# A change to a kernel

A Trainium2 kernel in Tile for eight cores. Each change is traced through the code before it is run; then its result is given, and at the end why.

## The inputs

From the reference program:

~~~python
D_MODEL = 2048
BATCH = 1
SEQ = 256
DEPTH = 2
N_META = 16
ATTN_HEADS = 16
ATTN_HEAD_DIM = 64
ATTN_WIDTH = ATTN_HEADS * ATTN_HEAD_DIM
Q_BLOCK = 128
CONV_WIDTH = D_MODEL - ATTN_WIDTH
CONV_K = 3
PROJ_WIDTH = 3 * ATTN_WIDTH + ATTN_HEADS + 3 * CONV_WIDTH
S5_GROUP = 16
S5_GROUPS = D_MODEL // S5_GROUP
S5_STATE = 64
S5_MIN_DECAY = 1e-4
S5_DT_MIN = 1e-3
S5_DT_MAX = 1e-1
FFN_HIDDEN = int(math.ceil(8 * D_MODEL / 3 / 256) * 256)
NORM_EPS = 1e-6
N_EVEN = (DEPTH + 1) // 2
N_ODD = DEPTH // 2
kernel_name = "fox_shortconv_s5_hybrid_trunk"
~~~

The reference program's inputs, by name, type and shape, before any split over the cores:

~~~text
x: bfloat16 [1, 256, 2048]
meta_tokens: bfloat16 [16, 2048]
norm_g: bfloat16 [2, 4, 2048]
ab_w_in: bfloat16 [1, 2048, 6160]
ab_b_f: bfloat16 [1, 16]
ab_conv_w: bfloat16 [1, 3, 1024]
ab_conv_b: bfloat16 [1, 1024]
ab_w_o: bfloat16 [1, 2048, 2048]
s5_a_re: bfloat16 [1, 128, 64]
s5_a_im: bfloat16 [1, 128, 64]
s5_log_step: bfloat16 [1, 128]
s5_b_re: bfloat16 [1, 128, 64, 16]
s5_b_im: bfloat16 [1, 128, 64, 16]
s5_c_re: bfloat16 [1, 128, 16, 64]
s5_c_im: bfloat16 [1, 128, 16, 64]
s5_d: bfloat16 [1, 2048]
s5_w_glu1: bfloat16 [1, 2048, 2048]
s5_w_glu2: bfloat16 [1, 2048, 2048]
ffn_w_gate: bfloat16 [2, 2048, 5632]
ffn_w_up: bfloat16 [2, 2048, 5632]
ffn_w_down: bfloat16 [2, 5632, 2048]
~~~

## The kernel

This version passes the check below. Parts that the changes do not touch are left out, as marked.

~~~python
import numpy as np
from concourse import mybir, bass
from concourse.masks import make_identity
AF = mybir.ActivationFunctionType
ALU = mybir.AluOpType
AX = mybir.AxisListType
BF = mybir.dt.bfloat16
F32 = mybir.dt.float32
AXES = ("core_a", "core_b", "hbm")
L = 272
LR = 256
NCH = 34
LNEXP = "natural_log_exp_and_others"
EPS = 1e-6
def input_shard_spec():
    ax = AXES
    return {
# ... lines 18 to 29 left out
        "s5_w_glu1": (None, None, ax),
        "s5_w_glu2": (None, None, ax),
        "ffn_w_gate": (None, None, ax),
        "ffn_w_up": (None, None, ax),
# ... lines 34 to 52 stand in the diff
    GROUP = [list(range(8))]
    out = outs[0]
    def tt(eng, o, a, b, op):
        return eng.tensor_tensor(out=o, in0=a, in1=b, op=op)
    def mul(eng, o, a, b):
        return tt(eng, o, a, b, ALU.mult)
    def add(eng, o, a, b):
        return tt(eng, o, a, b, ALU.add)
    def sub(eng, o, a, b):
        return tt(eng, o, a, b, ALU.subtract)
    def ts(eng, o, a, s1, op0, s2=None, op1=None):
        if op1 is None:
            return eng.tensor_scalar(out=o, in0=a, scalar1=s1, scalar2=None, op0=op0)
        return eng.tensor_scalar(out=o, in0=a, scalar1=s1, scalar2=s2, op0=op0, op1=op1)
    def stt(o, a, s, b, op0, op1):
        return V.scalar_tensor_tensor(out=o, in0=a, scalar=s, in1=b, op0=op0, op1=op1)
    def act(o, a, f, **kw):
        return S.activation(out=o, in_=a, func=f, **kw)
    import contextlib
    stack = contextlib.ExitStack()
    with stack:
        cp = stack.enter_context(tc.sbuf_pool(name="const", bufs=1))
        wp = stack.enter_context(tc.sbuf_pool(name="wts", bufs=1))
# ... lines 76 to 83 stand in the diff
            return ap_.tile(shape or [128, L], dt, name=name, tag="f1", bufs=14)
        def hb(name, shape=None, dt=BF):
            return ap_.tile(shape or [128, L], dt, name=name, tag="hb", bufs=8)
        def c1(name, shape, dt=F32):
            return ap_.tile(shape, dt, name=name, tag="c1", bufs=6)
        pp = stack.enter_context(tc.psum_pool(name="ps", bufs=1))
        def acc(name, dt=F32):
# ... lines 91 to 119 stand in the diff
        colb = {"q": 0, "k": 1024, "v": 2048, "gc": 3072 + 16 + 1024, "xc": 3072 + 16 + 2048, "gb": 3072 + 16}
        slot = {"q": (0, 0), "k": (0, 1), "v": (1, 0), "gc": (1, 1), "xc": (2, 0), "gb": (2, 1)}
        def load_in(n):
# ... lines 123 to 141 stand in the diff
        SY.dma_start(out=s5ab[8:16, :], in_=ins["s5_a_im"][0].rearrange("(q r) p -> q (r p)", r=2))
        lsb = cp.tile([128, 8], BF, name="lsb")
        lsv = ins["s5_log_step"].rearrange("o (q r) -> r o q", r=2)
        for r in range(2):
            SY.dma_start(out=lsb[64 * r:64 * r + 64, :], in_=lsv[r].broadcast_to([64, 8]))
        bw = cp.tile([128, 2, 8, 16], BF, name="bw")
        for ri, n in enumerate(("s5_b_re", "s5_b_im")):
            bv = ins[n][0].rearrange("(q r) p h -> r p q h", r=2)
            for r in range(2):
                SY.dma_start(out=bw[64 * r:64 * r + 64, ri], in_=bv[r])
        cw_in = cp.tile([128, 2, 2, 64], BF, name="cw_in")
        for ri, n in enumerate(("s5_c_re", "s5_c_im")):
            SY.dma_start(out=cw_in[:, ri], in_=ins[n][0].rearrange("(t g) h p -> (g h) t p", t=2))
# ... lines 155 to 180 stand in the diff
        invd = cp.tile([8, 128], F32, name="invd")
        V.memset(invd[:], 1.0 / 2048.0)
        onesb = cp.tile([128, 1], BF, name="onesb")
# ... lines 184 to 188 left out
        epsc = cp.tile([128, 1], F32, name="epsc")
        V.memset(epsc[:], EPS)
        ones1 = f1("ones1", [2, L])
        V.memset(ones1[:], 1.0)
        hpi = cp.tile([128, 1], F32, name="hpi")
        V.memset(hpi[:], float(np.pi / 2))
# ... lines 195 to 241 stand in the diff
        ts(V, zf[:], zf[:], bfc[:], ALU.add)
        az = f1("az", [2, L])
        act(az[:], zf[:], AF.Abs)
        act(az[:], az[:], AF.Exp, scale=-1.0)
        act(az[:], az[:], AF.Ln, bias=1.0)
        mnz = f1("mnz", [2, L])
        ts(V, mnz[:], zf[:], 0.0, ALU.min)
# ... lines 249 to 312 stand in the diff
        stt(cv[:], zc[:, 2:L + 2], cwf[:, 2:3], cv[:], ALU.mult, ALU.add)
        mul(V, cv[:], cv[:], r0b[:])
# ... lines 315 to 328 stand in the diff
        agS = [ap_.tile([24, L], F32, name=f"agS{i}") for i in range(5)]
# ... lines 330 to 339 stand in the diff
            st = pp.tile([1, 512], F32, name=name, tag="ms", bufs=2)
            for i, s in enumerate(srcs):
                T.matmul(st[0:1, 0:n], lhsT=onesb[:], rhs=s, start=(i == 0), stop=(i == len(srcs) - 1))
            sb = f1("stsb", [1, L])
            V.tensor_copy(out=sb[0:1, 0:n], in_=st[0:1, 0:n])
            return sb
        def bcast_sum(ag, n, name):
            ps = pp.tile([128, 512], F32, name=name, tag="ms", bufs=2)
            T.matmul(ps[:, 0:n], lhsT=invd[:], rhs=ag[0:8, 0:n], start=True, stop=True)
            return ps
        def ag_send(cc, dst, src, sem, pat, **sizes):
            return cc.remote_dma_broadcast_einops(dst, src, remote_sem=sem, repeat=pat, sizes=sizes or None)
        def mixer_out(cc, sems, mps, n, base, agm, agsA, agsB, gi, base_u, hown, pre, extra=None):
# ... lines 353 to 358 left out
            i0 = ag_send(cc, agm[:, :, 0, 0:n], mgg[:, 0, 0:n], sems[0], "R p f -> S p R f")
            sb = colsum([msq[:, t, 0:n] for t in range(2)], n, pre + "cs")
            i1 = ag_send(cc, agsA[0:8, 0:n], sb[0:1, 0:n], sems[1], "R p f -> S (R p) f")
            i2 = ag_send(cc, agm[:, :, 1, 0:n], mgg[:, 1, 0:n], sems[2], "R p f -> S p R f")
            for t in range(2):
                act(mg[:, t, 0:n], mps[t], AF.Copy, scale=Go[:, 4 * gi + 1, t:t + 1])
            if extra:
# ... lines 366 to 383 stand in the diff
            add(V, h1[:, :, 0:n], h1[:, :, 0:n], hown)
            hsq = f1(pre + "hsq", [128, 2, L], BF)
            act(hsq[:, :, 0:n], h1[:, :, 0:n], AF.Square)
            sb2 = colsum([hsq[:, t, 0:n] for t in range(2)], n, pre + "cs2")
            i3 = ag_send(cc, agsB[0:8, 0:n], sb2[0:1, 0:n], sems[3], "R p f -> S (R p) f")
            cc.wait_inc(sems[3], i3, acquire=[agsB[0:8, 0:n]])
# ... lines 390 to 392 left out
            r2 = rstd_from(rp2[:, 0:n], n, "r2")
            return u2, h1, r2, shh
        KORD = [2 * r + t for t in range(2) for r in range(8)]
        def ffn_hidden(cc, sems, u2, r2, n, wgu, agH, pre, extra=None):
            incs = []
            S.preload_act_table_set("silu_and_others")
            def mm(ps, c0, k):
                T.matmul(ps[:, 0:n], lhsT=wgu[:, k, c0:c0 + 128], rhs=u2[:, k, 0:n], start=(k == 0), stop=(k == 15))
            def finish(t, gp, up):
                if t < 5:
                    m, ga, ua, rr = 128, gp[:, 0:n], up[:, 0:n], r2[:, 0:n]
                else:
                    m, ga, ua, rr = 64, gp[0:64, 0:n], gp[64:128, 0:n], r2[64:128, 0:n]
                g1 = f1("g1")
                u1 = f1("u1")
                mul(V, g1[:m, 0:n], ga, r2[:m, 0:n])
                act(g1[:m, 0:n], g1[:m, 0:n], AF.Silu)
                mul(V, u1[:m, 0:n], ua, rr)
                hd = hb("hd")
                mul(V, hd[:m, 0:n], g1[:m, 0:n], u1[:m, 0:n])
                if t < 5:
                    dst = agH[:, 8 * t:8 * t + 8, 0:n]
                    incs.append((ag_send(cc, dst, hd[:, 0:n], sems[t], "R p f -> S p R f"), dst))
                else:
                    dst = agH[:, 40:44, 0:n]
                    incs.append((ag_send(cc, dst, hd[:64, 0:n], sems[t], "R (a p) f -> S (R p) a f", a=4), dst))
            head = [(acc(pre + "g"), acc(pre + "u")) for _ in range(2)]
            for k in KORD:
                for t in range(2):
                    mm(head[t][0], 128 * t, k)
                    mm(head[t][1], 768 + 128 * t, k)
            for t in range(2):
                finish(t, *head[t])
            if extra:
                extra()
            for t in range(2, 6):
                gp = acc(pre + "g")
                up = acc(pre + "u") if t < 5 else None
                for k in KORD:
                    mm(gp, 128 * t, k)
                if t < 5:
# ... lines 434 to 443 stand in the diff
            ab = cp.tile([128, 2, 8], F32, name="ab")
            V.tensor_copy(out=ab[:].rearrange("p a b -> p (a b)"), in_=abp[:, 0:16])
            lam = t("lam")
            ts(V, lam[:], ab[:, 0], -1e-4, ALU.min)
            dl = t("dl")
            act(dl[:], lsb[:], AF.Exp)
            x1, ang = t("x1"), t("ang")
            mul(V, x1[:], lam[:], dl[:])
            mul(V, ang[:], ab[:, 1], dl[:])
            em, po, mk = t("em"), t("po"), t("mk")
            act(em[:], x1[:], AF.Exp)
            ts(V, em[:], em[:], -1.0, ALU.add)
            xs = t("xs")
            ts(V, xs[:], x1[:], -0.4, ALU.max)
            ts(V, po[:], xs[:], 1.0 / 8, ALU.mult, 1.0, ALU.add)
            for d in (7, 6, 5, 4, 3, 2):
                mul(V, po[:], po[:], xs[:])
                ts(V, po[:], po[:], 1.0 / d, ALU.mult, 1.0, ALU.add)
            mul(V, po[:], po[:], xs[:])
            ts(V, mk[:], x1[:], -0.35, ALU.is_ge)
            sub(V, po[:], po[:], em[:])
            mul(V, po[:], po[:], mk[:])
            add(V, em[:], em[:], po[:])
            mag = t("mag")
            ts(V, mag[:], em[:], 1.0, ALU.add)
            kq = t("kq")
            rg = t("rg")
            MAGIC = 12582912.0
            ts(V, kq[:], ang[:], float(1.0 / (2 * np.pi)), ALU.mult)
            ts(V, kq[:], kq[:], MAGIC, ALU.add)
            ts(V, kq[:], kq[:], -MAGIC, ALU.add)
            p1, p2 = 6.28125, 0.0019350051879882812
            p3 = float(2 * np.pi - p1 - p2)
            for c in (p1, p2, p3):
# ... lines 478 to 490 stand in the diff
            nr, ni = t("nr"), t("ni")
            mul(V, nr[:], em[:], cs[:])
            add(V, nr[:], nr[:], cm1[:])
            mul(V, ni[:], mag[:], sn[:])
# ... lines 495 to 508 left out
            bb = cp.tile([128, 2, 8, 16], F32, name="bb")
# ... lines 510 to 518 left out
            pw = cp.tile([128, 2, 9, 8], F32, name="pw")
# ... lines 520 to 548 left out
            RT = cp.tile([128, 2, 8, NCH], F32, name="RT")
# ... lines 550 to 560 left out
            MD = cp.tile([128, 2, 8, 33], F32, name="MD")
            V.tensor_copy(out=MD[:], in_=m8[:].unsqueeze(1).unsqueeze(3).to_broadcast([128, 2, 8, 33]))
            V.memset(MD[:, :, :, 0:1], 0.0)
            CT = cp.tile([128, 2, 8, 16], F32, name="CT")
            cps = msc("cps", BF)
            for ri in range(2):
                for tt_ in range(2):
                    T.transpose(cps[0:64, (ri * 2 + tt_) * 128:(ri * 2 + tt_ + 1) * 128], cw_in[:, ri, tt_, :], identb[:])
            cpv = cps[0:64, 0:512].rearrange("p (a q r h) -> p a q r h", a=2, q=8, r=2)
            for r in range(2):
# ... lines 571 to 580 stand in the diff
                return a[:, r, 4 * h:4 * h + 4].unsqueeze(1).to_broadcast([128, n, 4, 16])
            E = V
            bbp = cp.tile([128, 2, 8, 32], BF, name="bbp")
            for r in range(2):
                ts(E, bbp[:, :, :, 16 * r:16 * r + 16], bb[:], padm[:, r:r + 1], ALU.mult)
            for src, n, dst in ((bb, 8, WT), (CT, 9, GD)):
                for ri in range(2):
                    for h in range(2):
# ... lines 589 to 593 left out
                        if dst is WT:
                            wa, wb = [a[:, 0:n].rearrange("p n q h -> p (n q) h").unsqueeze(2).to_broadcast([128, 32, 2, 16]) for a in (ta, tb2)]
                            tt(E, WT[:, ri, h].rearrange("p n q r h -> p (n q) r h"), wa, wb, ALU.add if ri else ALU.subtract)
                        elif ri == 0:
# ... lines 598 to 607 stand in the diff
                    for dh in range(2):
                        wps = msc("wps", BF)
# ... lines 610 to 615 stand in the diff
                for qq in range(4):
                    q = tt_ * 4 + qq
                    for ri in range(2):
                        T.matmul(kps[32 * qq:32 * qq + 32, 0:128], lhsT=bbp[:, ri, q, :], rhs=GD[:, ri, 0:8, q, :],
                                 start=(ri == 0), stop=(ri == 1), tile_position=(0, 32 * qq))
                kv = kps[:, 0:128].rearrange("p (d h) -> p d h", d=8).unsqueeze(2).to_broadcast([128, 8, 8, 16])
                mv = maskg.unsqueeze(1).unsqueeze(3).to_broadcast([128, 8, 8, 16])
                mul(V, KB[:, tt_], kv, mv)
                k0 = KB[:, tt_, 0].rearrange("p a b -> p (a b)")
# ... lines 625 to 658 stand in the diff
                gv = ins[n][0].rearrange("(k p) c -> p k c", p=128)
                for h in range(2):
# ... lines 661 to 666 stand in the diff
                ts(V, fg[:, t, :], fp[t][:, 0:L], Go[:, 3, t:t + 1], ALU.mult)
                act(fsq[0][:, t, :], fp[t][:, 0:L], AF.Square)
                mul(V, fsq[1][:, t, :], fg[:, t, :], h1[:, t, :])
                act(fsq[2][:, t, :], fp[t][:, 0:L], AF.Square, scale=Go[:, 3, t:t + 1])
            st3 = pp.tile([3, 512], F32, name="st3", tag="ms", bufs=2)
# ... lines 672 to 679 left out
            cc.wait_inc(sm_[6], i3, acquire=[agS[2][:]])
# ... lines 681 to 693 left out
            add(V, h2[:], h2[:], h1[:])
            u6 = f1("u6", [128, 2, L], BF)
            for t in range(2):
                stt(u6[:, t, :], h2[:, t, :], Go[:, 4, t:t + 1], r6[:], ALU.mult, ALU.mult)
# ... lines 698 to 706 stand in the diff
        u6v = u6[:].rearrange("p t (c j) -> p t c j", j=8)
        spq = [acc(f"sq{i}") for i in range(4)]
        spv = [a[:, 0:136].rearrange("p (r t c) -> p r t c", r=2, t=2) for a in spq]
# ... lines 710 to 732 left out
        V.tensor_tensor_scan(out=fl(zz[:]), data0=fl(MD[:]), data1=fl(vv[:]), initial=0.0, op0=ALU.mult, op1=ALU.add)
# ... lines 734 to 740 left out
        for q in range(8):
            t_, qq = q // 4, q % 4
            for j in range(8):
                for ri in range(2):
                    T.matmul(ypv[t_][32 * qq:32 * qq + 32, :, j], lhsT=CW[:, ri, j, q, :], rhs=xs_[:, ri, q, :],
                             start=False, stop=(q % 4 == 3 and j == 7 and ri == 1), tile_position=(0, 32 * qq), skip_group_check=True)
        gl = f1("gl", [128, 2, LR], BF)
        for t in range(2):
            act(gl[:, t, :], yp[t][:, 16:L], AF.Gelu_apprx_tanh)
# ... lines 750 to 770 stand in the diff
        agH1 = hp.tile([128, 44, LR], BF, name="agH1", offset=0)
        with tc.collective(replica_groups=GROUP, shared_outs=[agH1[:]], sems=6) as cc:
            sm_ = cc.sems
            ffn_hidden(cc, sm_, u4, r4, LR, wgu1, agH1, "f1")
            h3b = f1("h3b", [128, 2, LR], BF)
# ... lines 776 to 788 left out
        with tc.collective(replica_groups=GROUP, shared_outs=[agA[:], agR[:], agF[:]], sems=3) as cc:
            sm_ = cc.sems
            i0 = ag_send(cc, agX, h3t[:], sm_[0], "R p t f -> S p t R f")
# ... lines 792 to 797 left out
            i1 = ag_send(cc, agF[:], ssf[:], sm_[1], "R p t -> S p R t")
            i2 = ag_send(cc, agO, fo[:], sm_[2], "R p t f -> S p t R f")
            cc.wait_inc(sm_[0], i0, acquire=[agR[:]])
            cc.wait_inc(sm_[1], i1, acquire=[agF[:]])
            cc.wait_inc(sm_[2], i2, acquire=[agA[:]])
            rsF = cp.tile([128, 2], F32, name="rsF")
            V.tensor_reduce(out=rsF[:], in_=agF[:].rearrange("p r t -> p t r"), axis=AX.X, op=ALU.add)
# ... lines 805 to 811 stand in the diff
                    SY.dma_start(out=out[0, 128 * t:128 * t + 128, 1024 * h:1024 * h + 1024], in_=ob[:, 1024 * h:1024 * h + 1024])
~~~

## The check

Each version is built for the chip and then run in the instruction-level simulator with its race detector on. The run must end, and the outputs must be finite and agree with the reference within bounds. A version can fail by a data race, a semaphore race, a deadlock, NaN or inf, wrong values, a read of memory that it has not written, or a refusal by the build. The simulator fills memory that was never written with NaN and refuses most reads of bytes that still belong to an earlier tile. Tile gives a tile its slot at its first write; tiles of one tag take their slots in the order in which the code first writes them, while other ready work may be reordered; a deadlock over slots is found when the kernel is built.

## Change 1, to the kernel above

~~~diff
--- before.py
+++ after.py
@@ -34,19 +34,18 @@
         "ffn_w_down": (None, None, ax),
     }
 def _consts():
-    c = np.zeros((128, 128 + 128 + 8 + 2 + 384 + 128), np.float32)
+    c = np.zeros((128, 128 + 8 + 2 + 128), np.float32)
     p = np.arange(128)
-    c[:, 0:128] = np.eye(128)
-    c[:, 128:256] = np.where(p[None, :] <= p[:, None], 0.0, -1e30)
+    c[:, 0:128] = np.where(p[None, :] <= p[:, None], 0.0, -1e30)
     for g in range(8):
-        c[:, 256 + g] = (p // 16 == g)
+        c[:, 128 + g] = (p // 16 == g)
     for a in range(2):
-        c[:, 264 + a] = (p // 64 == a)
-    c[:, 650:778] = ((p[:, None] % 32) // 16 == p[None, :] // 64)
+        c[:, 136 + a] = (p // 64 == a)
+    c[:, 138:266] = ((p[:, None] % 32) // 16 == p[None, :] // 64)
+    e = np.zeros((24, 3, 128), np.float32)
     for i in range(3):
-        for r in range(8):
-            c[r * 3 + i, 266 + i * 128: 266 + (i + 1) * 128] = 1.0 / 2048.0
-    return c
+        e[i::3, i] = 1.0 / 2048.0
+    return c, e
 def kernel(tc, ins, outs):
     nc = tc.nc
     V, S, P, T, SY = nc.vector, nc.scalar, nc.gpsimd, nc.tensor, nc.sync
@@ -76,8 +75,8 @@
         dp = stack.enter_context(tc.sbuf_pool(name="wdp", bufs=1))
         hp = stack.enter_context(tc.sbuf_pool(name="hp", bufs=1))
         ap_ = stack.enter_context(tc.sbuf_pool(name="acts", bufs=1))
-        def big(name, shape, dt=BF):
-            return ap_.tile(shape, dt, name=name, tag="big", bufs=4)
+        def big(tag, name, shape, dt=BF):
+            return ap_.tile(shape, dt, name=name, tag="big" + tag, bufs=1)
         def f2(name, shape=None, dt=F32):
             return ap_.tile(shape or [128, 2, L], dt, name=name, tag="f2", bufs=5)
         def f1(name, shape=None, dt=F32):
@@ -91,29 +90,29 @@
             return pp.tile([128, 512], dt, name=name, tag="acc", bufs=6)
         def msc(name, dt=F32):
             return pp.tile([128, 512 if dt == F32 else 1024], dt, name=name, tag="ms", bufs=2)
-        stack.enter_context(tc.manual_schedule(engines={mybir.EngineType.Activation}))
+        stack.enter_context(tc.manual_schedule())
         pid = nc.partition_id()
-        x01 = big("x01", [128, 2, 2048])
-        xT = big("xT", [128, 16, L])
-        u0 = big("u0", [128, 16, L])
-        xj = big("xj", [128, 2, 2048])
+        x01 = big("A", "x01", [128, 2, 2048])
+        xT = big("D", "xT", [128, 16, L])
+        u0 = big("C", "u0", [128, 16, L])
+        xj = big("B", "xj", [128, 2, 2048])
         xt = [x01[:, 0, :], x01[:, 1, :], xj[:, 0, :]]
         junk = xj[:, 1, :]
         x = ins["x"][0]
         glt = cp.tile([128, 128], BF, name="glt")
+        SY.dma_start(out=xt[2][0:16, :], in_=x[240:256, :])
         SY.dma_start(out=xt[0][0:16, :], in_=ins["meta_tokens"][:, :])
         SY.dma_start(out=xt[0][16:128, :], in_=x[0:112, :])
+        SY.dma_start(out=glt[:], in_=ins["norm_g"].rearrange("l n (k p) -> (l n k) p", p=128))
         SY.dma_start(out=xt[1][:, :], in_=x[112:240, :])
-        SY.dma_start(out=xt[2][0:16, :], in_=x[240:256, :])
-        SY.dma_start(out=glt[:], in_=ins["norm_g"].rearrange("l n (k p) -> (l n k) p", p=128))
-        carr = _consts()
+        carr, earr = _consts()
         ctab = nc.inline_tensor(carr)
+        etab = nc.inline_tensor(earr)
         cst = cp.tile([128, carr.shape[1]], F32, name="cst")
-        identf = cst[:, 0:128]
-        maskg = cst[:, 256:264]
-        padm = cst[:, 264:266]
-        maskw = cst[:, 650:778]
-        selst = cst[0:24, 266:650].rearrange("p (i m) -> p i m", i=3)
+        selst = cp.tile([24, 3, 128], F32, name="selst")
+        maskg = cst[:, 128:136]
+        padm = cst[:, 136:138]
+        maskw = cst[:, 138:266]
         wi = ins["ab_w_in"][0].rearrange("(k p) c -> p k c", p=128)
         wfg = cp.tile([128, 16, 2], BF, name="wfg")
         w8 = [dp.tile([128, 16, 256], BF, name=f"win{i}", offset=8192 * i) for i in range(3)]
@@ -123,19 +122,20 @@
             i, h = slot[n]
             SY.dma_start(out=w8[i][:, :, h * 128:(h + 1) * 128], in_=wi[:, :, bass.ds(pid * 128 + colb[n], 128)])
         load_in("q")
+        load_in("k")
         SY.dma_start(out=wfg[:], in_=wi[:, :, bass.ds(pid * 2 + 3072, 2)])
-        SY.dma_start(out=cst[:], in_=ctab[:, :])
         bfc = cp.tile([2, 1], BF, name="bfc")
         SY.dma_start(out=bfc[:], in_=ins["ab_b_f"].rearrange("o h -> h o"))
-        for n in ("k", "v", "gc", "xc"):
+        SY.dma_start(out=cst[:], in_=ctab[:, :])
+        for n in ("v", "gc", "xc"):
             load_in(n)
         cwc = cp.tile([128, 4], BF, name="cwc")
         SY.dma_start(out=cwc[:, 0:3], in_=ins["ab_conv_w"][0].rearrange("j c -> c j"))
         SY.dma_start(out=cwc[:, 3:4], in_=ins["ab_conv_b"].rearrange("o c -> c o"))
         load_in("gb")
-        wo = big("wo", [128, 16, 256])
+        wo = big("A", "wo", [128, 16, 256])
         wov = ins["ab_w_o"][0].rearrange("(k p) c -> p k c", p=128)
-        for h in (1, 0):
+        for h in (0, 1):
             SY.dma_start(out=wo[:, 8 * h:8 * h + 8], in_=wov[:, 8 * h:8 * h + 8])
         s5ab = cp.tile([16, 128], BF, name="s5ab")
         SY.dma_start(out=s5ab[0:8, :], in_=ins["s5_a_re"][0].rearrange("(q r) p -> q (r p)", r=2))
@@ -155,26 +155,31 @@
         dcol = cp.tile([128, 2], BF, name="dcol")
         SY.dma_start(out=dcol[:], in_=ins["s5_d"][0].rearrange("(t p) -> p t", p=128))
         g13b = cp.tile([128, 256], BF, name="g13b")
-        SY.dma_start(out=g13b[:], in_=ins["norm_g"][1, 3:4, bass.ds(pid * 256, 256)].broadcast_to([128, 256]))
         def load_ffn(l):
             wgu = wp.tile([128, 16, 1408], BF, name=f"wgu{l}", tag="wgu")
             gv = ins["ffn_w_gate"][l].rearrange("(k p) c -> p k c", p=128)
             uv = ins["ffn_w_up"][l].rearrange("(k p) c -> p k c", p=128)
-            for k in range(0, 16, 4):
-                SY.dma_start(out=wgu[:, k:k + 4, 0:704], in_=gv[:, k:k + 4, :])
-                SY.dma_start(out=wgu[:, k:k + 4, 768:1408], in_=uv[:, k:k + 4, 0:640])
+            for c0, c1_ in ((0, 256), (256, 512), (512, 704)):
+                for k in range(0, 16, 8):
+                    SY.dma_start(out=wgu[:, k:k + 8, c0:c1_], in_=gv[:, k:k + 8, c0:c1_])
+                    ce = min(c1_, 640)
+                    SY.dma_start(out=wgu[:, k:k + 8, 768 + c0:768 + ce], in_=uv[:, k:k + 8, c0:ce])
             SY.dma_start(out=wgu[:, :, 704:768], in_=uv[:, :, 640:704])
             wd = dp.tile([128, 44, 256], BF, name=f"wd{l}", offset=0)
             dv = ins["ffn_w_down"][l].rearrange("(r c) n -> c r n", r=8)
             for t in range(5):
-                SY.dma_start(out=wd[:, 8 * t:8 * t + 8, :], in_=dv[128 * t:128 * t + 128])
+                for r in (0, 4):
+                    SY.dma_start(out=wd[:, 8 * t + r:8 * t + r + 4, :], in_=dv[128 * t:128 * t + 128, r:r + 4])
             for r in range(8):
                 SY.dma_start(out=wd[16 * r:16 * r + 16, 40:44, :],
                              in_=ins["ffn_w_down"][l, 704 * r + 640:704 * r + 704].rearrange("(a p) n -> p a n", a=4))
             return wgu, wd
         wgu0, wd0 = load_ffn(0)
+        SY.dma_start(out=selst[:], in_=etab[:, :, :])
         identb = cp.tile([128, 128], BF, name="identb")
         make_identity(nc, identb[:])
+        identf = cp.tile([128, 128], F32, name="identf")
+        P.tensor_copy(out=identf[:], in_=identb[:])
         onesf = cp.tile([128, 128], F32, name="onesf")
         V.memset(onesf[:], 1.0)
         maskb = cp.tile([128, 128], BF, name="maskb")
@@ -195,47 +200,58 @@
         S.preload_act_table_set(LNEXP)
         ssx = cp.tile([128, 3], F32, name="ssx")
         V.memset(ssx[:], 1.0)
+        act(junk[:16], xt[2][:16], AF.Square, accum_out=ssx[:16, 2:3])
         act(junk[:], xt[0][:], AF.Square, accum_out=ssx[:, 0:1])
+        act(junk[:], xt[1][:], AF.Square, accum_out=ssx[:, 1:2])
+        rcx = cp.tile([128, 3], F32, name="rcx")
+        act(rcx[:], ssx[:], AF.Ln, scale=1.0 / 2048.0, bias=epsc[:])
+        act(rcx[:], rcx[:], AF.Exp, scale=-0.5)
         G = cp.tile([128, 8, 16], F32, name="G")
         Go = cp.tile([128, 8, 2], F32, name="Go")
+        gps = msc("gps", BF)
+        T.transpose(gps[:, 0:128], glt[:], identb[:])
+        V.tensor_copy(out=G[:].rearrange("p a b -> p (a b)"), in_=gps[:, 0:128])
+        xg2 = big("B", "xg2", [128, 16, L])
         for kk in range(0, 16, 2):
             tp = pp.tile([128, 2, L], BF, name="tp", tag="acc", bufs=6)
             for j in range(2):
                 k = kk + j
                 for i, n in ((0, 128), (1, 128), (2, 16)):
                     T.transpose(tp[:, j, i * 128:i * 128 + n], xt[i][:n, k * 128:(k + 1) * 128], identb[:n, :n])
-            if kk == 0:
-                gps = msc("gps", BF)
-                T.transpose(gps[:, 0:128], glt[:], identb[:])
-                V.tensor_copy(out=G[:].rearrange("p a b -> p (a b)"), in_=gps[:, 0:128])
-            if (kk // 2) % 2 == 0:
-                V.tensor_copy(out=xT[:, kk:kk + 2, :], in_=tp[:])
-            else:
-                S.copy(out=xT[:, kk:kk + 2, :], in_=tp[:])
-            for k in (kk, kk + 1):
-                ts(V, u0[:, k, :], xT[:, k, :], G[:, 0, k:k + 1], ALU.mult)
-        V.tensor_copy(out=Go[:], in_=G[:, :, bass.ds(pid * 2, 2)])
-        act(junk[:], xt[1][:], AF.Square, accum_out=ssx[:, 1:2])
-        act(junk[:16], xt[2][:16], AF.Square, accum_out=ssx[:16, 2:3])
-        rcx = cp.tile([128, 3], F32, name="rcx")
-        act(rcx[:], ssx[:], AF.Ln, scale=1.0 / 2048.0, bias=epsc[:])
-        act(rcx[:], rcx[:], AF.Exp, scale=-0.5)
-        r0p = msc("r0p")
-        for i, n in ((0, 128), (1, 128), (2, 16)):
-            dg = f1("dg", [128, 128])
-            ts(V, dg[:n, :n], cst[:n, 0:n], rcx[:n, i:i + 1], ALU.mult)
-            T.matmul(r0p[:, i * 128:i * 128 + n], lhsT=onesf[:n, :], rhs=dg[:n, :n], start=True, stop=True)
-        r0b = f1("r0b")
-        V.tensor_copy(out=r0b[:], in_=r0p[:, 0:L])
-        V.tensor_copy(out=maskb[:], in_=cst[:, 128:256])
-        sel = cp.tile([2, 2, 128], F32, name="sel")
-        for h in range(2):
-            V.tensor_copy(out=sel[:, h, :], in_=cst[0:2, h:h + 1].to_broadcast([2, 128]))
+            for j in range(2):
+                ts(V, u0[:, kk + j, :], tp[:, j, :], G[:, 0, kk + j:kk + j + 1], ALU.mult)
+            S.copy(out=xT[:, kk:kk + 2, :], in_=tp[:])
         def proj(w, c0, m, name):
             ps = acc(name)
             for k in range(16):
                 T.matmul(ps[:m, 0:L], lhsT=w[:, k, c0:c0 + m], rhs=u0[:, k, :], start=(k == 0), stop=(k == 15))
             return ps
+        def wsl(n):
+            i, h = slot[n]
+            return w8[i], h * 128
+        qT = hb("qT")
+        kT = hb("kT")
+        vT = hb("vT")
+        qps = proj(*wsl("q"), 128, "qps")
+        r0p = msc("r0p")
+        for i, n in ((0, 128), (1, 128), (2, 16)):
+            dg = f1("dg", [128, 128])
+            ts(V, dg[:n, :n], identf[:n, 0:n], rcx[:n, i:i + 1], ALU.mult)
+            T.matmul(r0p[:, i * 128:i * 128 + n], lhsT=onesf[:n, :], rhs=dg[:n, :n], start=True, stop=True)
+        r0b = f1("r0b")
+        V.tensor_copy(out=r0b[:], in_=r0p[:, 0:L])
+        stt(qT[:], qps[:, 0:L], 0.125, r0b[:], ALU.mult, ALU.mult)
+        V.tensor_copy(out=Go[:], in_=G[:, :, bass.ds(pid * 2, 2)])
+        r0s = f1("r0s")
+        mul(P, r0s[:], r0b[:], r0b[:])
+        for k in range(16):
+            ts(P, xg2[:, k, :], xT[:, k, :], G[:, 2, k:k + 1], ALU.mult)
+        ps = proj(*wsl("k"), 128, "kps")
+        mul(V, kT[:], ps[:, 0:L], r0b[:])
+        V.tensor_copy(out=maskb[:], in_=cst[:, 0:128])
+        sel = cp.tile([2, 2, 128], F32, name="sel")
+        for h in range(2):
+            V.tensor_copy(out=sel[:, h, :], in_=identf[0:2, h:h + 1].to_broadcast([2, 128]))
         fps = proj(wfg, 0, 2, "fps")
         zf = f1("zf", [2, L])
         mul(V, zf[:], fps[0:2, 0:L], r0b[0:2, :])
@@ -249,64 +265,80 @@
         sub(V, mnz[:], az[:], mnz[:])
         negc = f1("negc", [2, L])
         V.tensor_tensor_scan(out=negc[:], data0=ones1[:], data1=mnz[:], initial=0.0, op0=ALU.mult, op1=ALU.add)
-        def wsl(n):
-            i, h = slot[n]
-            return w8[i], h * 128
-        qT = hb("qT")
-        kT = hb("kT")
-        vT = hb("vT")
-        ps = proj(*wsl("q"), 128, "qps")
-        stt(qT[:], ps[:, 0:L], 0.125, r0b[:], ALU.mult, ALU.mult)
-        ps = proj(*wsl("k"), 128, "kps")
-        mul(V, kT[:], ps[:, 0:L], r0b[:])
-        ps = proj(*wsl("v"), 128, "vps")
-        mul(V, vT[:], ps[:, 0:L], r0b[:])
+        xown = f1("xown", [128, 2, L], BF)
+        gg = cp.tile([128, 2, 2], F32, name="gg")
+        mul(V, gg[:, 0, :], Go[:, 1, :], Go[:, 2, :])
+        mul(V, gg[:, 1, :], Go[:, 5, :], Go[:, 6, :])
+        QT = ((0, 128), (128, 128), (256, 16))
+        sps = [acc("sps0"), acc("sps1"), acc("sps2a"), acc("sps2b")]
+        def sview(qt, hh):
+            q0, qn = QT[qt]
+            kn = q0 + qn
+            return sps[2 + hh][:qn, 0:kn] if qt == 2 else sps[hh][:qn, q0:q0 + kn]
+        for qt, (q0, qn) in enumerate(QT):
+            kn = q0 + qn
+            for hh in range(2):
+                b0 = 64 * hh
+                sv = sview(qt, hh)
+                T.matmul(sv, lhsT=qT[b0:b0 + 64, q0:kn], rhs=kT[b0:b0 + 64, 0:kn], start=True, stop=False)
+                T.matmul(sv, lhsT=sel[:, hh, 0:qn], rhs=negc[:, 0:kn], start=False, stop=False)
+                T.matmul(sv[:, q0:kn], lhsT=identb[:qn, :qn], rhs=maskb[:qn, :qn], start=False, stop=True)
+        vps = proj(*wsl("v"), 128, "vps")
+        pes = []
+        for qt, (q0, qn) in enumerate(QT):
+            kn = q0 + qn
+            nm = c1("nm", [128, 2])
+            sm = c1("sm", [128, 2])
+            pe = ap_.tile([128, 2, L], BF, name=f"pe{qt}", tag="f1", bufs=14)
+            for hh in range(2):
+                V.tensor_reduce(out=nm[:qn, hh:hh + 1], in_=sview(qt, hh), axis=AX.X, op=ALU.max, negate=True)
+            for hh in range(2):
+                act(pe[:qn, hh, :kn], sview(qt, hh), AF.Exp, bias=nm[:qn, hh:hh + 1], accum_out=sm[:qn, hh:hh + 1])
+            pes.append((pe, sm))
+        mul(V, vT[:], vps[:, 0:L], r0b[:])
         vtp = msc("vtp", BF)
         for i, n in ((0, 128), (1, 128), (2, 16)):
             T.transpose(vtp[:n, i * 128:(i + 1) * 128], vT[:, i * 128:i * 128 + n], identb[:])
         vtok = ap_.tile([128, 3, 128], BF, name="vtok")
-        V.tensor_copy(out=vtok[:, 0:2, :].rearrange("p a b -> p (a b)"), in_=vtp[:, 0:256])
-        V.tensor_copy(out=vtok[0:16, 2, :], in_=vtp[0:16, 256:384])
-        QT = ((0, 128), (128, 128), (256, 16))
+        S.copy(out=vtok[:, 0:2, :].rearrange("p a b -> p (a b)"), in_=vtp[:, 0:256])
+        S.copy(out=vtok[0:16, 2, :], in_=vtp[0:16, 256:384])
+        for pe, sm in pes:
+            qn = QT[pes.index((pe, sm))][1]
+            kn = sum(QT[pes.index((pe, sm))])
+            V.reciprocal(out=sm[:qn], in_=sm[:qn])
+            for hh in range(2):
+                ts(V, pe[:qn, hh, :kn], pe[:qn, hh, :kn], sm[:qn, hh:hh + 1], ALU.mult)
+        pT = ap_.tile([128, 2, 3, L], BF, name="pT", tag="GD", bufs=1)
+        for qt, (q0, qn) in enumerate(QT):
+            kn = q0 + qn
+            pe = pes[qt][0]
+            tps = msc("tps", BF)
+            tv = tps[:, 0:2 * (qt + 1) * qn].rearrange("p (h b q) -> p h b q", h=2, b=qt + 1)
+            for hh in range(2):
+                for kb in range(qt + 1):
+                    kbn = min(128, kn - kb * 128)
+                    T.transpose(tv[:kbn, hh, kb, :], pe[:qn, hh, kb * 128:kb * 128 + kbn], identb[:qn, :qn])
+            nb = min(qt + 1, 2)
+            V.tensor_copy(out=pT[:, :, 0:nb, q0:kn], in_=tv[:, :, 0:nb, :])
+            if qt == 2:
+                V.tensor_copy(out=pT[:16, :, 2, q0:kn], in_=tv[:16, :, 2, :])
         oT = hb("oT")
+        ops = acc("ops")
         for hh in range(2):
             b0 = 64 * hh
-            pT = f2(f"pT{hh}", [128, 3, L], BF)
-            for qt, (q0, qn) in enumerate(QT):
-                kn = q0 + qn
-                sps = acc("sps")
-                T.matmul(sps[:qn, :kn], lhsT=qT[b0:b0 + 64, q0:kn], rhs=kT[b0:b0 + 64, 0:kn], start=True, stop=False)
-                T.matmul(sps[:qn, :kn], lhsT=sel[:, hh, 0:qn], rhs=negc[:, 0:kn], start=False, stop=False)
-                T.matmul(sps[:qn, q0:kn], lhsT=identb[:qn, :qn], rhs=maskb[:qn, :qn], start=False, stop=True)
-                nm = c1("nm", [128, 1])
-                V.tensor_reduce(out=nm[:qn], in_=sps[:qn, :kn], axis=AX.X, op=ALU.max, negate=True)
-                pe = hb("pe")
-                sm = c1("sm", [128, 1])
-                act(pe[:qn, :kn], sps[:qn, :kn], AF.Exp, bias=nm[:qn], accum_out=sm[:qn])
-                V.reciprocal(out=sm[:qn], in_=sm[:qn])
-                ts(V, pe[:qn, :kn], pe[:qn, :kn], sm[:qn], ALU.mult)
-                tps = msc("tps", BF)
-                for kb in range(qt + 1):
-                    kbn = min(128, kn - kb * 128)
-                    T.transpose(tps[:kbn, kb * 128:kb * 128 + qn], pe[:qn, kb * 128:kb * 128 + kbn], identb[:qn, :qn])
-                for kb in range(qt + 1):
-                    kbn = min(128, kn - kb * 128)
-                    V.tensor_copy(out=pT[:kbn, kb, q0:kn], in_=tps[:kbn, kb * 128:kb * 128 + qn])
-            ops = acc("ops")
             for kb, (k0, kbn) in enumerate(QT):
-                T.matmul(ops[b0:b0 + 64, k0:L], lhsT=vtok[:kbn, kb, b0:b0 + 64], rhs=pT[:kbn, kb, k0:L],
-                         start=(kb == 0), stop=(kb == 2))
-            V.tensor_copy(out=oT[b0:b0 + 64, :], in_=ops[b0:b0 + 64, 0:L])
+                T.matmul(ops[b0:b0 + 64, k0:L], lhsT=vtok[:kbn, kb, b0:b0 + 64], rhs=pT[:kbn, hh, kb, k0:L],
+                         start=(kb == 0), stop=(kb == 2), skip_group_check=True)
         gcs = f1("gcs")
         zc = f1("zc", [128, L + 2])
-        V.memset(zc[:, 0:2], 0.0)
+        P.memset(zc[:, 0:2], 0.0)
+        cwf = cp.tile([128, 4], F32, name="cwf")
+        P.tensor_copy(out=cwf[:], in_=cwc[:])
         ps = proj(*wsl("gc"), 128, "gcps")
-        mul(V, gcs[:], ps[:, 0:L], r0b[:])
-        mul(V, gcs[:], gcs[:], r0b[:])
+        V.tensor_copy(out=oT[:], in_=ops[:, 0:L])
+        mul(V, gcs[:], ps[:, 0:L], r0s[:])
         ps = proj(*wsl("xc"), 128, "xcps")
         mul(V, zc[:, 2:], ps[:, 0:L], gcs[:])
-        cwf = cp.tile([128, 4], F32, name="cwf")
-        V.tensor_copy(out=cwf[:], in_=cwc[:])
         cv = f1("cv")
         ts(V, cv[:], zc[:, 0:L], cwf[:, 0:1], ALU.mult, cwf[:, 3:4], ALU.add)
         stt(cv[:], zc[:, 1:L + 1], cwf[:, 1:2], cv[:], ALU.mult, ALU.add)
@@ -315,14 +347,6 @@
         ps = proj(*wsl("gb"), 128, "gbps")
         cT = hb("cT")
         mul(V, cT[:], ps[:, 0:L], cv[:])
-        xg2 = big("xg2", [128, 16, L])
-        for k in range(16):
-            ts(V, xg2[:, k, :], xT[:, k, :], G[:, 2, k:k + 1], ALU.mult)
-        xown = f1("xown", [128, 2, L], BF)
-        V.tensor_copy(out=xown[:], in_=xT[:, bass.ds(pid * 2, 2), :])
-        gg = cp.tile([128, 2, 2], F32, name="gg")
-        mul(V, gg[:, 0, :], Go[:, 1, :], Go[:, 2, :])
-        mul(V, gg[:, 1, :], Go[:, 5, :], Go[:, 6, :])
         agA = ap_.tile([128, 16, L], BF, name="agA")
         agM = ap_.tile([128, 8, 2, L], BF, name="agM")
         agH0 = hp.tile([128, 44, L], BF, name="agH0", offset=0)
@@ -330,10 +354,12 @@
         agF = ap_.tile([128, 8, 2], F32, name="agF")
         def fl3(a):
             return a.rearrange("p a b c -> p a (b c)")
-        def rstd_from(ps_ap, n, name, dt=F32):
+        def rstd_from(ps_ap, n, name, hcopy=None):
             r = f1(name)
             ln = f1("ln")
             act(ln[:, 0:n], ps_ap, AF.Ln, bias=epsc[:])
+            if hcopy is not None:
+                act(hcopy[:, 0:n], ln[:, 0:n], AF.Exp, scale=-0.5)
             act(r[:, 0:n], ln[:, 0:n], AF.Exp, scale=-0.5)
             return r
         def colsum(srcs, n, name):
@@ -366,18 +392,16 @@
                 extra()
             cc.wait_inc(sems[1], i1, acquire=[agsA[0:8, 0:n]])
             rp = bcast_sum(agsA, n, pre + "rp")
-            r1 = rstd_from(rp[:, 0:n], n, "r1")
             r1h = hb(pre + "r1h")
-            V.tensor_copy(out=r1h[:, 0:n], in_=r1[:, 0:n])
+            r1 = rstd_from(rp[:, 0:n], n, "r1", r1h)
             cc.wait_inc(sems[0], i0, acquire=[agm[:, :, 0, 0:n]])
             cc.wait_inc(sems[2], i2, acquire=[agm[:, :, 1, 0:n]])
-            u2 = big(pre + "u2", [128, 16, L])
+            u2 = big("C" if gi == 0 else "D", pre + "u2", [128, 16, L])
             u2v = u2[:, :, 0:n].rearrange("p (r t) f -> p r t f", t=2)
-            for t in range(2):
-                for r in range(0, 8, 4):
-                    rb = r1h[:, 0:n].unsqueeze(1).to_broadcast([128, 4, n])
-                    mul(V, u2v[:, r:r + 4, t, :], agm[:, r:r + 4, t, 0:n], rb)
-                    add(V, u2v[:, r:r + 4, t, :], u2v[:, r:r + 4, t, :], base_u(r, t))
+            for t, ra, re in ((0, 0, 2), (0, 2, 5), (0, 5, 8), (1, 0, 4), (1, 4, 8)):
+                rb = r1h[:, 0:n].unsqueeze(1).to_broadcast([128, re - ra, n])
+                mul(V, u2v[:, ra:re, t, :], agm[:, ra:re, t, 0:n], rb)
+                add(V, u2v[:, ra:re, t, :], u2v[:, ra:re, t, :], base_u(ra, re, t))
             h1 = f2(pre + "h1")
             rb = r1[:, 0:n].unsqueeze(1).to_broadcast([128, 2, n])
             mul(V, h1[:, :, 0:n], mg[:, :, 0:n], rb)
@@ -434,10 +458,12 @@
                     for k in KORD:
                         mm(up, 768 + 128 * t, k)
                 finish(t, gp, up)
+                if extra:
+                    extra()
             S.preload_act_table_set(LNEXP)
             for t, (i, d) in enumerate(incs):
                 cc.wait_inc(sems[t], i, acquire=[d])
-        def s5_small_a():
+        def s5_small():
             t = lambda n: cp.tile([128, 8], F32, name=n)
             abp = msc("abp", BF)
             T.transpose(abp[:, 0:16], s5ab[:], identb[0:16, 0:16])
@@ -478,13 +504,13 @@
                 ts(V, rg[:], kq[:], -c, ALU.mult)
                 add(V, ang[:], ang[:], rg[:])
             ts(V, ang[:], ang[:], 3.1415925, ALU.min, -3.1415925, ALU.max)
-            return t, ab, lam, em, mag, ang
-        def s5_small_b(t, ab, lam, em, mag, ang):
             sn, cs, sh = t("sn"), t("cs"), t("sh")
+            S.preload_act_table_set("silu_and_others")
             act(sn[:], ang[:], AF.Sin)
             act(sh[:], ang[:], AF.Sin, scale=0.5)
             act(cs[:], ang[:], AF.Abs)
             act(cs[:], cs[:], AF.Sin, scale=-1.0, bias=hpi[:])
+            S.preload_act_table_set(LNEXP)
             cm1 = t("cm1")
             mul(V, cm1[:], sh[:], sh[:])
             ts(V, cm1[:], cm1[:], -2.0, ALU.mult)
@@ -571,10 +597,9 @@
                 for ri in range(2):
                     V.tensor_copy(out=CT[64 * r:64 * r + 64, ri], in_=cpv[:, ri, :, r, :])
             return bb, pw, CT, RT, MD
-        def s5_big(bb, pw, CT):
-            WT = big("WT", [128, 2, 2, 8, 4, 2, 16])
-            CW = big("CW", [128, 2, 8, 8, 32])
-            GD = ap_.tile([128, 2, 9, 8, 16], BF, name="GD")
+        def s5_big(bb, pw, CT, res):
+            WT = big("D", "WT", [128, 2, 2, 8, 4, 2, 16])
+            GD = ap_.tile([128, 2, 9, 8, 16], BF, name="GD", tag="GD", bufs=1)
             def pwh(r, n, h):
                 return pw[:, r, 0:n, 4 * h:4 * h + 4].unsqueeze(3).to_broadcast([128, n, 4, 16])
             def vh(a, r, n, h):
@@ -598,10 +623,13 @@
                             sub(E, dst[:, ri, :, hs, :], ta[:, 0:n], tb2[:, 0:n])
                         else:
                             stt(fl3(dst[:, ri, :, hs, :]), fl3(ta[:, 0:n]), -1.0, fl3(tb2[:, 0:n]), ALU.mult, ALU.subtract)
+                        yield
+            CW = big("A", "CW", [128, 2, 8, 8, 32])
             for ri in range(2):
                 for r in range(2):
                     ts(E, CW[:, ri, :, :, 16 * r:16 * r + 16], GD[:, ri, 1:9], padm[:, r:r + 1], ALU.mult)
-            WTT = big("WTT", [128, 2, 2, 8, 128])
+                yield
+            WTT = big("B", "WTT", [128, 2, 2, 8, 128])
             mw = maskw.unsqueeze(1).to_broadcast([128, 4, 128])
             for tt_ in range(2):
                 for ri in range(2):
@@ -610,6 +638,7 @@
                         for d in range(4):
                             T.transpose(wps[:, d * 128:(d + 1) * 128], WT[:, ri, tt_, 4 * dh + d].rearrange("p q r h -> p (q r h)"), identb[:])
                         mul(V, WTT[:, tt_, ri, 4 * dh:4 * dh + 4], wps[:, 0:512].rearrange("p (a b) -> p a b", a=4), mw)
+                        yield
             KB = ap_.tile([128, 2, 8, 8, 16], BF, name="KB")
             for tt_ in range(2):
                 kps = msc("kps2")
@@ -625,34 +654,45 @@
                 dcf = c1("dcf", [128, 1])
                 V.tensor_copy(out=dcf[:], in_=dcol[:, tt_:tt_ + 1])
                 stt(k0, identf, dcf[:], k0, ALU.mult, ALU.add)
-            return CW, WTT, KB
-        s5box = []
+                yield
+            res.extend((CW, WTT, KB))
         outsA = [agA[:], agM[:], agS[0][:], agS[1][:]]
         with tc.collective(replica_groups=GROUP, shared_outs=outsA, sems=6) as cc:
             sm_ = cc.sems
+            i1 = ag_send(cc, agA[:, 0:8, :], oT[:], sm_[1], "R p f -> S p R f")
             i0 = ag_send(cc, agA[:, 8:16, :], cT[:], sm_[0], "R p f -> S p R f")
-            i1 = ag_send(cc, agA[:, 0:8, :], oT[:], sm_[1], "R p f -> S p R f")
-            cc.wait_inc(sm_[0], i0, acquire=[agA[:, 8:16, :]])
+            bb, pw, CT, RT, MD = s5_small()
+            V.tensor_copy(out=xown[:], in_=xT[:, bass.ds(pid * 2, 2), :])
+            s5res = []
+            gen = s5_big(bb, pw, CT, s5res)
+            def step(n=1):
+                for _ in range(n):
+                    next(gen, None)
             cc.wait_inc(sm_[1], i1, acquire=[agA[:, 0:8, :]])
             mp = [acc(f"mp{t}") for t in range(2)]
-            for j, k in enumerate(list(range(8, 16)) + list(range(8))):
+            for k in range(8):
                 for t in range(2):
-                    T.matmul(mp[t][:, 0:L], lhsT=wo[:, k, 128 * t:128 * t + 128], rhs=agA[:, k, :], start=(j == 0), stop=(j == 15))
-            def base0(r, t):
-                return xg2[:].rearrange("p (r t) f -> p r t f", t=2)[:, r:r + 4, t, :]
+                    T.matmul(mp[t][:, 0:L], lhsT=wo[:, k, 128 * t:128 * t + 128], rhs=agA[:, k, :], start=(k == 0), stop=False)
+            cc.wait_inc(sm_[0], i0, acquire=[agA[:, 8:16, :]])
+            for t in range(2):
+                for k in range(8, 16):
+                    T.matmul(mp[t][:, 0:L], lhsT=wo[:, k, 128 * t:128 * t + 128], rhs=agA[:, k, :], start=False, stop=(k == 15))
+            def base0(ra, re, t):
+                return xg2[:].rearrange("p (r t) f -> p r t f", t=2)[:, ra:re, t, :]
             u2, h1, r2, shh = mixer_out(cc, sm_[2:6], [mp[t][:, 0:L] for t in range(2)], L, None, agM, agS[0], agS[1], 0, base0, xown[:], "a",
-                                    lambda: s5box.append(s5_small_a()))
+                                    lambda: step(2))
         with tc.collective(replica_groups=GROUP, shared_outs=[agH0[:], agS[2][:]], sems=7) as cc:
             sm_ = cc.sems
-            def tables():
-                bb, pw, CT, RT, MD = s5_small_b(*s5box[0])
-                s5box.append((RT, MD) + tuple(s5_big(bb, pw, CT)))
-            ffn_hidden(cc, sm_[0:6], u2, r2, L, wgu0, agH0, "f0", tables)
-            RT, MD, CW, WTT, KB = s5box[1]
+            ffn_hidden(cc, sm_[0:6], u2, r2, L, wgu0, agH0, "f0", step)
             fp = [acc(f"fp{t}") for t in range(2)]
             for k in range(44):
                 for t in range(2):
                     T.matmul(fp[t][:, 0:L], lhsT=wd0[:, k, 128 * t:128 * t + 128], rhs=agH0[:, k, :], start=(k == 0), stop=(k == 43))
+                if k % 3 == 2:
+                    step()
+            for _ in gen:
+                pass
+            CW, WTT, KB = s5res
             glu = []
             for n in ("s5_w_glu1", "s5_w_glu2"):
                 w = hp.tile([128, 16, 256], BF, name=n, offset=8192 * len(glu))
@@ -661,6 +701,7 @@
                     SY.dma_start(out=w[:, 8 * h:8 * h + 8], in_=gv[:, 8 * h:8 * h + 8])
                 glu.append(w)
             wgu1, wd1 = load_ffn(1)
+            SY.dma_start(out=g13b[:], in_=ins["norm_g"][1, 3:4, bass.ds(pid * 256, 256)].broadcast_to([128, 256]))
             fg = f2("fg")
             fsq = [f1(f"fsq{i}", [128, 2, L], BF) for i in range(3)]
             for t in range(2):
@@ -698,9 +739,9 @@
             h2g = f1("h2g", [128, 2, LR], BF)
             for t in range(2):
                 ts(V, h2g[:, t, :], h2[:, t, 16:], Go[:, 6, t:t + 1], ALU.mult)
-        agR = big("agR", [128, 8, 2, LR])
+        agR = big("C", "agR", [128, 8, 2, LR])
         outsB = [agR[:], agA[:], agM[:], agS[3][:], agS[4][:]]
-        cc_ctx = tc.collective(replica_groups=GROUP, shared_outs=outsB, sems=6)
+        cc_ctx = tc.collective(replica_groups=GROUP, shared_outs=outsB, sems=7)
         cc = cc_ctx.__enter__()
         i4 = ag_send(cc, agR[:], h2g[:], cc.sems[5], "R p t f -> S p R t f")
         S.preload_act_table_set("gelu_apprx_tanh_and_others")
@@ -750,21 +791,27 @@
         S.preload_act_table_set(LNEXP)
         agG = agA[:, :, 0:LR].rearrange("p (r t) f -> p r t f", t=2)
         sm_ = cc.sems
-        i0 = ag_send(cc, agG, gl[:], sm_[0], "R p t f -> S p R t f")
-        cc.wait_inc(sm_[0], i0, acquire=[agA[:]])
+        i0 = ag_send(cc, agG[:, :, 0, :], gl[:, 0, :], sm_[0], "R p f -> S p R f")
+        i5 = ag_send(cc, agG[:, :, 1, :], gl[:, 1, :], sm_[6], "R p f -> S p R f")
+        cc.wait_inc(sm_[0], i0, acquire=[agG[:, :, 0, :]])
         zp = [[acc(f"zp{w}{t}") for t in range(2)] for w in range(2)]
         m1 = f2("m1", [128, 2, LR])
+        for k in KORD[:8]:
+            for t in range(2):
+                for w in range(2):
+                    T.matmul(zp[w][t][:, 0:LR], lhsT=glu[w][:, k, 128 * t:128 * t + 128], rhs=agA[:, k, 0:LR], start=(k == 0), stop=False)
+        cc.wait_inc(sm_[6], i5, acquire=[agG[:, :, 1, :]])
         for t in range(2):
             for w in (1, 0):
-                for k in range(16):
-                    T.matmul(zp[w][t][:, 0:LR], lhsT=glu[w][:, k, 128 * t:128 * t + 128], rhs=agA[:, k, 0:LR], start=(k == 0), stop=(k == 15))
+                for k in KORD[8:]:
+                    T.matmul(zp[w][t][:, 0:LR], lhsT=glu[w][:, k, 128 * t:128 * t + 128], rhs=agA[:, k, 0:LR], start=False, stop=(k == 15))
             sg = f1("sg", [128, LR])
             act(sg[:], zp[1][t][:, 0:LR], AF.Exp, scale=-1.0)
             ts(V, sg[:], sg[:], 1.0, ALU.add)
             V.reciprocal(out=sg[:], in_=sg[:])
             mul(V, m1[:, t, :], zp[0][t][:, 0:LR], sg[:])
-        def base1(r, t):
-            return agR[:, r:r + 4, t, :]
+        def base1(ra, re, t):
+            return agR[:, ra:re, t, :]
         cc.wait_inc(sm_[5], i4, acquire=[agR[:]])
         u4, h3, r4, _ = mixer_out(cc, sm_[1:5], [m1[:, t, :] for t in range(2)], LR, None, agM, agS[3], agS[4], 1, base1, h2[:, :, 16:], "b")
         cc_ctx.__exit__(None, None, None)
@@ -805,7 +852,7 @@
             act(rsF[:], rsF[:], AF.Ln, scale=1.0 / 2048.0, bias=epsc[:])
             act(rsF[:], rsF[:], AF.Exp, scale=-0.5)
             for t in range(2):
-                ob = big(f"ob{t}", [128, 2048])
+                ob = big("AB"[t], f"ob{t}", [128, 2048])
                 for h in range(2):
                     stt(ob[:, 1024 * h:1024 * h + 1024].rearrange("p (r f) -> p r f", r=4), agO[:, t, 4 * h:4 * h + 4, :], rsF[:, t:t + 1],
                         agX[:, t, 4 * h:4 * h + 4, :], ALU.mult, ALU.add)
~~~

### Trace

1. Hunks in order.
 - `_consts`: identity dropped, columns renumbered, separate `e` of [24,3,128].
 - `big`: four one-slot tags A to D.
 - `manual_schedule()` covers every engine; input DMAs reordered; `selst` becomes its own tile.
 - `load_in`, `cst`, `wo` and `g13b` DMAs reordered; `load_ffn` split; `identf` copied on GpSimd.
 - Norm: squares first, `u0` read from PSUM, `xg2` and `r0s` on GpSimd.
 - Attention: four score tiles, `pe` in tag f1, `pT` in tag GD, one `ops` bank.
 - `rstd_from(hcopy)`; `u2` in chunks 2,3,3,4,4.
 - `ffn_hidden` calls `extra` after each later tile; `s5_small` merged; `s5_big` a generator.
 - First collective swaps its sends; the fifth has 7 semaphores and splits the `gl` send.

2. Constants. Mask 0:128, `maskg` 128:136, `padm` 136:138 and `maskw` 138:266 match the writes (`c[:, 136 + a]`, `c[:, 138:266]`), width 266. `e[i::3, i]` fills rows i, i+3, ..., i+21, which are the old `r*3+i`. Bytes: 266·4 = 1064, plus `identf` 512 and `selst` 1536, give 3112, exactly the old 778·4. The mask copy reads `cst[:, 0:128]`. No old offset remains in the printed lines.

3. `identf` is now a tile. `dg` and `sel` slice it, and GpSimd writes it from `identb` first. One unchanged line, `stt(k0, identf, dcf[:], k0, ...)`, passes it bare, where it used to be the view `cst[:, 0:128]`. Does an operand accept a tile without `[:]`? No printed line settles it, and the Trainium skill does not say. This remains an H risk, not a finding.

4. Tag order.
 - A: x01, wo, CW, ob0. B: xj, xg2, WTT, ob1. C: u0, a-u2, agR. D: xT, WT, b-u2.
 - Is `xg2` given xj's slot too early, since `big("B", "xg2", ...)` precedes the transposes of `xt[2]`? A slot goes with the first write, `ts(P, xg2[:, k, :], ...)`, which comes after those transposes.
 - Largest sizes are A 8192, the others 8704 bytes, no more than four old slots.
 - WT's first write follows `xown` on the Vector queue; GpSimd's reads of xT are waited for. CW follows the `wo` matmuls, and WTT follows the `xg2` adds.

5. Can in-order SP block for ever? `wo` waits for x01's release: two squares on Scalar and the transposes. Those transposes need `identb`, accumulator slots freed by `u0` and `xT` writes, and G from `glt`, whose DMA is earlier. Nothing in the printed path needs a DMA after `wo`. `wd0` at offset 0 waits for the w8 projections through "gb". Those need `cst`, `bfc` and `wfg`, all issued before `wo`. `selst` behind `wd0` has no printed early read. Lines 184 to 188 are left out and not judged. `g13b` has no printed read before its new DMA. No cycle appears.

6. FFN loads. Gate columns 0:256, 256:512, 512:704 cover 704. Up columns use `ce` = 256, 512, 640, filling 768:1408; 704:768 comes from the separate DMA. k takes 0 and 8. `wd` takes r = 0:4 and 4:8 for t = 0..4, giving slots 0..39; 40:44 is unchanged. Every byte is written.

7. Scores. Tile `sps[0]` holds query tile 0 at 0:128 and tile 1 at 128:384; tile 2 uses 0:272 of its own bank. Does tile 1's `start=True` destroy tile 0's result? Tile 0's group is complete, its last matmul covering columns 0:128. The Trainium skill's PSUM page says `first_mm` clears bits over the bank and not data, so the sums stay. No two score groups accumulate in one bank at once.

8. Accumulator slots (6). In order: eight tp, qps, kps, fps, four sps, vps, ops, gcps. Even in strict rotation, sps2b replaces qps, vps replaces kps, ops replaces fps and gcps replaces sps0, all read by earlier Vector or Scalar instructions that need no later matmul. Vector does the maxima before `vT`; Scalar does the exponentials before the `vtok` copies; reciprocals follow. No cross wait.

9. `pT`. Query tile 0 writes block 0, columns 0:128; tile 1 writes blocks 0 and 1, 128:256; tile 2 writes blocks 0 and 1, 256:272, and 16 rows of block 2. The matmuls read block 0 from 0, block 1 from 128, and block 2 from 256 on 16 rows. All read bytes are written. `tv` is 256, 512 and 96 elements of 1024; each run is even, so transpose pairs land in place. `pT` is 3264 bytes and GD 4608; GD's first write waits for `ops`.

10. `ops`. Head 0 writes partitions 0:64, head 1 64:128, same bank. Does the second start clear the first? The zero region is bank by quadrants written, so 64:128 leaves 0:64 alone. `skip_group_check=True` is added to these matmuls, whose column ranges are unchanged.

11. Slots of f1 (14): ones1, three dg, r0b, r0s, zf, az, mnz, negc, three pe, zc make 14. gcs may take ones1, dead after the scan; cv and xown take dg slots. `pe` is 2·272·2 = 1088 bytes, which fits a slot. Tag c1: three nm and three sm are 6 of 6, in the printed lines. No wait closes on itself.

12. GpSimd operands: `r0s`, `xg2`, the `zc` memset and `cwf` are all SBUF; none touches PSUM. `zc[:, 0:2]` and `zc[:, 2:]` together are complete before `cv`. `gcs` gets r0b² once, as the two multiplies did.

13. Tables. The old Sin ran after `preload_act_table_set("silu_and_others")` in `ffn_hidden`; the new code loads that set around Sin and restores LNEXP. Exponentials before it run under LNEXP. In `rstd_from` both Exp reads come after Ln, and `r1h` is written before u2.

14. Generator. Yields: 8 table blocks, 2 CW, 8 WTT, 2 KB = 20. Steps: 2 in the mixer, then 1+4 in `ffn_hidden`, so 7. The down loop has k = 2, 5, ..., 41, 14 steps. The 20th yield and `res.extend` come within 21; draining is harmless and the three-way unpack holds. The transposes use "ms" banks while `fp` accumulates in "acc" banks, so no open group is cleared.

15. First collective. `i1` pairs with sm_[1] and agA 0:8, `i0` with sm_[0] and 8:16; the mixer has sm_[2:6]. Each semaphore carries one send. `mp` starts at k = 0 and stops at 15 for both t. u2 ranges (0,2),(2,5),(5,8) and (0,4),(4,8) cover eight ranks twice.

16. Fifth collective. Semaphores 0 and 6 for `gl` halves, 1 to 4 mixer, 5 for agR: seven, none shared. KORD[:8] is 0,2,...,14, the t = 0 half acquired first; KORD[8:] is 1,...,15 after the second wait. Start at 0 and stop at 15 fall at the ends. The four zp groups are in separate tiles. b-u2 in D follows WT; agR in C follows a-u2's last read.

17. Weighing: no data, semaphore, slot or value fault follows from the printed lines. The riskiest new access is head 1 opening a group in the `ops` bank, closed by the quadrant zero region and `tile` partitions 64:128. The bare `identf` operand and in-order SP waits leave some doubt. The forecast is that the version passes.

Verdict before the run: it passes the check (chance of passing: 75 in 100).

### Result

The version passed the check.

## Why change 1 passed

A near version deadlocked:

~~~text
concourse.bass_interp.DeadlockException: Deadlock detected!
Tile tp_306 (needed by I-307, InstMatmult from kernel.py::220) is waiting for a slot of tag 'acc' of pool 'ps' (bufs=6); all of that tag's slots are held by tp_246, tp_256, tp_266, tp_276, tp_286, tp_296.
Tile xT_122 (needed by I-255, InstTensorCopy from kernel.py::223) is waiting for a slot of tag 'big' of pool 'acts' (bufs=4); all of that tag's slots are held by u0_123, wo_152, x01_121, xj_124.
[cut]
~~~

From that version to this one (the hunks that bear on the fault; 9 others are left out):

~~~diff
--- before.py
+++ after.py
@@ -76,6 +76,6 @@
         hp = stack.enter_context(tc.sbuf_pool(name="hp", bufs=1))
         ap_ = stack.enter_context(tc.sbuf_pool(name="acts", bufs=1))
-        def big(name, shape, dt=BF):
-            return ap_.tile(shape, dt, name=name, tag="big", bufs=4)
+        def big(tag, name, shape, dt=BF):
+            return ap_.tile(shape, dt, name=name, tag="big" + tag, bufs=1)
         def f2(name, shape=None, dt=F32):
             return ap_.tile(shape or [128, 2, L], dt, name=name, tag="f2", bufs=5)
@@ -93,8 +93,8 @@
         stack.enter_context(tc.manual_schedule())
         pid = nc.partition_id()
-        x01 = big("x01", [128, 2, 2048])
-        xT = big("xT", [128, 16, L])
-        u0 = big("u0", [128, 16, L])
-        xj = big("xj", [128, 2, 2048])
+        x01 = big("A", "x01", [128, 2, 2048])
+        xT = big("D", "xT", [128, 16, L])
+        u0 = big("C", "u0", [128, 16, L])
+        xj = big("B", "xj", [128, 2, 2048])
         xt = [x01[:, 0, :], x01[:, 1, :], xj[:, 0, :]]
         junk = xj[:, 1, :]
@@ -134,5 +134,5 @@
         SY.dma_start(out=cwc[:, 3:4], in_=ins["ab_conv_b"].rearrange("o c -> c o"))
         load_in("gb")
-        wo = big("wo", [128, 16, 256])
+        wo = big("A", "wo", [128, 16, 256])
         wov = ins["ab_w_o"][0].rearrange("(k p) c -> p k c", p=128)
         for h in (0, 1):
~~~

The easiest place to break was the scratch tag. Under `tc.manual_schedule()` the order of first writes decides who holds a slot. In the near version `x01`, `xj`, `u0`, `xT`, `wo` and others shared `tag="big", bufs=4`. The first writes in code order are the x DMAs into `x01` and `xj`, the `wo` DMA, then `u0` by `ts(V, u0[:, kk + j, :], tp...)`, and only then `xT` by `S.copy`. So `u0`, `wo`, `x01` and `xj` held all four slots, exactly the message's list. `xT` waited; its copies are readers of each `tp`, so no `tp` was freed; six filled tag 'acc', and the seventh transpose group blocked. `x01` and `xj` could not be released because those remaining transposes read them.

The rule comes from the message and the stated slot rule: a tile takes its slot at first write and keeps it until its last access.

`big("A", "wo", ...)` now makes `wo` wait for `x01` alone, while `xT` has `big("D", ...)` and is written at once. Each later tile in a tag follows a tile whose remaining readers do not need the later one: A x01, wo, CW, ob0; B xj, xg2, WTT, ob1; C u0, a-u2, agR; D xT, WT, b-u2. `pT` moved to tag GD.

On a chip. No chip run of this version is shown, and a pass in the simulator leaves that open.

The trace in hindsight. The forecast was right. Step 4 decided it, with step 5 checking that the `wo` wait on SP feeds back into nothing. Step 4 named the tags but not that the old shared tag with `wo` issued early was the danger. Step 17 called `ops` the riskiest access; the near version's `ops` lines are not printed, and its deadlock was over 'big'. One count is false: steps 1 and 16 call the collective over `outsB` the fifth, but it is the third that the printed code opens; no conclusion rests on that. The sums hold: 1064 + 512 + 1536 = 3112 and 8 + 2 + 8 + 2 = 20 yields against 7 + 14 = 21 steps. Step 3's doubt about bare `identf` and step 5's about SP are settled for the build. Steps 5 and 11 leave left-out lines aside.

To carry over. When a kernel goes to manual schedule with a prefetch DMA issued early, list each tag's first writes in code order and check that every tile waiting for a slot follows one whose remaining readers do not need the waiting tile.
